# A change to a kernel

A Trainium2 kernel in raw Bass. Each change is traced through the code before it is run; then its result is given, and at the end why.

## The inputs

From the reference program:

~~~python
D_MODEL = 2048
BATCH = 1
SEQ = 512
DEPTH = 2
MIX_WIDTH = D_MODEL
EPS = 1e-6
BLOCK = 128
NEG = -1e30
SWA_WIDTH = MIX_WIDTH // 2
SWA_HEAD_DIM = 64
SWA_Q_HEADS = SWA_WIDTH // SWA_HEAD_DIM
SWA_KV_HEADS = 2
SWA_GROUP = SWA_Q_HEADS // SWA_KV_HEADS
WINDOW = 128
MLA_WIDTH = MIX_WIDTH - SWA_WIDTH
MLA_V_DIM = 128
MLA_HEADS = MLA_WIDTH // MLA_V_DIM
MLA_NOPE_DIM = 128
MLA_ROPE_DIM = 64
MLA_QK_DIM = MLA_NOPE_DIM + MLA_ROPE_DIM
Q_LORA_RANK = 384
KV_LORA_RANK = 256
ROPE_THETA = 10000.0
A_Q = SWA_Q_HEADS * SWA_HEAD_DIM
A_KV = SWA_KV_HEADS * SWA_HEAD_DIM
A_GATE = SWA_WIDTH
B_GATE = MLA_WIDTH
IN_WIDTH = A_Q + 2 * A_KV + A_GATE + Q_LORA_RANK + KV_LORA_RANK + MLA_ROPE_DIM + B_GATE
DEPTH_2 = 1
N_META = 16
SB_HEADS = 8
SB_HEAD_DIM = D_MODEL // 16
SB_WIDTH = SB_HEADS * SB_HEAD_DIM
POOL_WINDOWS = (2, 4, 8, 16)
POOL_GROUPS = len(POOL_WINDOWS)
POOL_WIDTH = D_MODEL // 2
POOL_GROUP_DIM = POOL_WIDTH // POOL_GROUPS
Q_BLOCK = 128
RMS_EPS = 1e-6
def setup_inputs(seed=0):
    out = dict(first_inputs(seed))
    for name, value in second_inputs(seed + 1).items():
        if name != "x":
            out[name + "_2"] = value
    return out
def setup_inputs(seed=0):
    import zlib
    import numpy as np
    out = dict(_drawn_inputs(seed))
    spreads = {}
    factors = {'attn_norm_g': 6.916,
     'swa_sinks': 3.745,
     'q_a_norm_g': 8.0,
     'kv_a_norm_g': 8.0,
     'meta_tokens_2': 4.388,
     'norm_gain_2': 5.622,
     'final_gain_2': 2.845}
    for name, (base, spread) in spreads.items():
        noise = np.random.default_rng([zlib.crc32(name.encode()), seed]).standard_normal(out[name].shape)
        drawn = base * np.exp(spread * noise) if base else spread * noise
        out[name] = __import__('jax').numpy.asarray(drawn.astype(out[name].dtype))
    for name, factor in factors.items():
        out[name] = (out[name] * factor).astype(out[name].dtype)
    return out
~~~

## The kernel

This version passes the check below. Parts that the changes do not touch are left out, as marked.

~~~python
from contextlib import ExitStack
import concourse.bass as bass
from concourse import mybir
import numpy as np
P = 128
D = 2048
T = 512
KT = D // P
NB = T // P
META = 16
TM = T + META
SWA_GROUPS = 4
MLA_HEADS = 8
ROPE = 64
SB_HEADS = 8
POOL_WINDOWS = (2, 4, 8, 16)
EPS = 1e-6
RAW = 2
RING = 3
MASKED = -1e30
SWA_SCALE = 64.0 ** -0.5
MLA_SCALE = 192.0 ** -0.5
SB_SCALE = 128.0 ** -0.5
C_KA, C_GA, C_CQ, C_CKV, C_KR, C_GB = 1024, 1280, 2304, 2688, 2944, 3008
C2_U, C2_GP, C2_MA, C2_MP = 4096, 5120, 6144, 8192
ALU = mybir.AluOpType
ACT = mybir.ActivationFunctionType
F32 = mybir.dt.float32
F32R = mybir.dt.float32r
AX_X = mybir.AxisListType.X
SCORE_AT = {"swa": (0, 128, 384, 640), "mla": (0, 128, 384, 768), "sb": (0, 144, 416, 816)}
PT_AT = {"swa": (0, 256, 512, 768), "mla": (0, 512, 896, 1152), "sb": (0, 512, 896, 1152)}
PT_COLS = {"swa": 896, "mla": 1280, "sb": 1280}
SB_COLS = 1344
OUT_ORDER = list(range(KT - 4, KT)) + list(range(KT - 4))
EARLY_READS = {"mla0": range(5), "mla1": range(2), "swa": (0, 1), "sb": (0, 1, 2)}
def plan_groups():
    groups = []
    def group(kind, l, i, ktiles, outs, **more):
        groups.append({**dict(kind=kind, l=l, i=i, chunks=[ktiles[a:a + 2] for a in range(0, len(ktiles), 2)],
                              outs=outs, banks=(0, 1, 2, 3)), **more})
    full = list(range(KT))
    for l in range(2):
        group("cq", l, 0, full, ["cq0", "cq1", "cq2", "kr"])
        group("ckv", l, 0, full, ["ckv0", "ckv1", "k", "v"])
        for i in range(SWA_GROUPS):
            group("swa", l, i, full, ["q0", "q1", "g0", "g1"])
        for i in range(2):
            group("gb", l, i, full, ["g0", "g1", "g2", "g3"])
        for h in range(0, MLA_HEADS, 2):
            group("mla0", l, h // 2, [], ["qn", "qr both", "kn", "v both, half the tokens", "v, other half"],
                  banks=(0, 1, 2, 3, 0))
            group("mla1", l, h // 2, [], ["qn", "kn"], banks=(2, 3))
# ... lines 54 to 65 left out
def plan_steps():
# ... lines 67 to 70 left out
    def chunk(g, what, kts):
        chunks.append((g, what, kts))
        return len(chunks) - 1
    def later(gap, *step):
        rank = {"values": 1, "hi": 2, "output": 2, "read": 3, "mla_norm": 4, "gate_log": 5}.get(step[0], 0)
        waiting.append((slot[0] + gap, rank, number[0], step))
        number[0] += 1
    def product(n, a, m, first, last):
        kind = groups[n]["kind"]
        steps.append(("mm", n, a, m, first, last))
        if last and m in EARLY_READS.get(kind, ()):
            if kind in ("mla0", "mla1"):
                if m < 3:
                    steps.append(("hi", n, m))
                else:
                    later(5 - m, "hi", n, m)
            lag = {1: 1, 3: 3, 4: 2}.get(m) if kind == "mla0" else None
            if lag is None:
                steps.append(("read", n, m))
            else:
                later(lag, "read", n, m)
        slot[0] += 1
        for item in sorted(w for w in waiting if w[0] <= slot[0]):
            steps.append(item[3])
            waiting.remove(item)
    def head(kind, l, h, e, gaps):
        j = len(heads)
        heads.append(dict(kind=kind, l=l, h=h, e=e, j=j))
        for gap, name in gaps:
            later(gap, name, j)
# ... lines 101 to 108 left out
    for n, g in enumerate(groups):
        kind, l, i = g["kind"], g["l"], g["i"]
        if kind == "cq" or (kind == "sb" and i == 0):
            later(26 if n == 0 else 12, "sum_x", l)
        if kind in ("mla0", "mla1"):
            queries, others = {"mla0": ((0, 1), (2, 3, 4)), "mla1": ((0,), (1,))}[kind]
            a = chunk(n, "q_b", [0, 1])
            for m in queries:
                product(n, a, m, True, False)
            a = chunk(n, "q_b", [2])
            for m in queries:
                product(n, a, m, False, True)
            a = chunk(n, "kv_b", [0, 1])
            for m in others:
                product(n, a, m, True, True)
        else:
            last = len(g["chunks"]) - 1
            for c, kts in enumerate(g["chunks"]):
                a = chunk(n, kind, kts)
                for m in range(4):
                    product(n, a, m, c == 0, c == last)
                if kind in ("sb", "pool"):
                    steps.append(("meta", n, a, c))
                if kind == "gb" and i == 1 and c == 2:
                    steps.append(("fetch_latents", l, a))
                if kind == "mix" and i == 7 and c < 7:
                    steps.append(("fetch_merged", a, c))
                if kind == "wo" and c == 5:
                    steps.append(("x_fetch", n))
                if c == 4 and ((kind == "pool" and i > 0) or (kind == "mix" and i == 0)):
                    t = i - 1 if kind == "pool" else 3
                    a = chunk(n, "pool_w", [t])
                    steps.append(("pool_mix", a, t))
        if kind not in ("mla0", "mla1"):
            steps.append(("evac", n))
        if kind == "cq":
            later(9, "norm_latent", l, 0)
        if kind == "ckv":
            later(8, "norm_latent", l, 1)
            later(22, "swa_values", l)
        if kind == "swa":
            for k in range(4):
# ... lines 151 to 158 left out
        if kind in ("sb", "pool"):
# ... lines 160 to 164 left out
        if kind == "pool":
            later(4, "pool", n)
        if kind in ("swa", "gb", "sb", "pool", "mix"):
            at = (4, 7, 10) if kind == "swa" else (2, 4, 6)
            for k in range(4 if kind == "gb" and i == 1 else 1):
                if kind == "gb" and i == 1:
                    at = ((4, 7, 9), (11, 13, 15), (22, 28, 30), (32, 38, 40))[k]
                for gap, name in zip(at, ("gate_log", "gate_min", "gate_mul")):
# ... lines 173 to 176 left out
    for at, step in enumerate(steps):
        ordered.append(step)
        c = step[2] if step[0] in ("mm", "meta") else step[1] if step[0] == "pool_mix" else None
        if c is not None:
            behind = [s for s in steps[at + 1:at + 60] if s[0] in ("mm", "meta") and s[2] == c]
            if not behind and c + RING < len(chunks):
# ... lines 183 to 186 left out
def hybrid_program(nc, a, out):
# ... lines 188 to 205 left out
        elif step[0] == "pool_mix":
            done += 2
            chunk_done[step[1]] = done
    group_done = {}
    for c, (gi, what, kts) in enumerate(chunks):
        if what != "pool_w":
            group_done[gi] = chunk_done[c]
    def tile(kind, l, i, m):
        return tile_no[group_at[kind, l, i], m]
    banks_scored, banks_turned, ys = 0, 0, 0
    for h in heads:
        h["score0"], h["turn0"], h["y0"] = banks_scored, banks_turned, ys
        banks_scored += {"swa": 2, "mla": 3, "sb": 3}[h["kind"]]
        banks_turned += {"swa": 2, "mla": 3, "sb": 4}[h["kind"]]
        ys += 0 if h["kind"] == "swa" and h["e"] == 0 else 1
    first_sb = next(h["j"] for h in heads if h["kind"] == "sb")
    y_count = {(h["kind"], h["l"], h["h"]): h["y0"] + 1 for h in heads}
    x_scr = [nc.dram_tensor(f"x_scr{l}", (D, T), F32, kind="Internal").ap() for l in range(2)]
    latent_scr = nc.dram_tensor("latent_scr", (2, P, 6 * 2 * T), F32, kind="Internal").ap()
    merged_scr = nc.dram_tensor("merged_scr", (KT, P, 2 * T), F32, kind="Internal").ap()
    with ExitStack() as ctx:
        def sb(name, shape, dt=F32):
            return ctx.enter_context(nc.sbuf_tensor(name, shape, dt))
        def sem(name):
            return ctx.enter_context(nc.semaphore(name))
        act_in = sb("act_in", [P, KT, 2, T], F32R)
        mixed = sb("mixed", [P, KT, 2, T], F32R)
        meta_in = sb("meta_in", [P, KT, 2, META], F32R)
        w_raw = sb("w_raw", [P, RAW, 2, T])
        w_hi = sb("w_hi", [P, RING, 2, T], F32R)
        w_lo = sb("w_lo", [P, RING, 2, T], F32R)
        pt = sb("pt", [P, 2, 1280], F32R)
        probs = sb("probs", [P, SB_COLS])
        probs2 = sb("probs2", [P, SB_COLS])
        buf = sb("buf", [P, 4, T])
        tmp, gate = buf[:, 0:2, :], buf[:, 2:4, :]
        r_x = sb("r_x", [P, T])
# ... lines 243 to 254 left out
        delta = sb("delta", [P, 3 * P])
        ident_r = sb("ident_r", [P, P], F32R)
        causal_r = sb("causal_r", [P, P], F32R)
        strict_r = sb("strict_r", [P, P], F32R)
        gains = sb("gains", [P, 114])
        sinks = sb("sinks", [P, 2, 16])
        sinks8 = sb("sinks8", [P, 2, 16])
        stat = sb("stat", [P, 8, NB])
        bank = [ctx.enter_context(nc.psum_tensor(f"bank{i}", [P, T], F32)) for i in range(4)]
        work = [ctx.enter_context(nc.psum_tensor(f"work{i}", [P, T], F32)) for i in range(3)]
        o_bank = ctx.enter_context(nc.psum_tensor("o_bank", [P, T], F32))
        G_ATTN = (0, 16)
        G_NORM2, G_FINAL1, G_FINAL2, G_BOTH = 32, 48, 64, 80
        G_LATENT = ((96, 99), (101, 104))
        G_POOL = 106
        a_flat = act_in[:, :, :, :].rearrange("p k s t -> p (k s t)")
        def latent(i):
            return act_in[:, i, :, :]
        kr_mla = act_in[:, 5, :, :]
        def qn_mla(h):
            return act_in[:, 6 + h % 2, :, :]
        def kn_mla(h):
            return act_in[:, 8 + h % 2, :, :]
        def qr_mla(pair):
            return act_in[:, 10 + pair % 2, :, :]
        def v_mla(pair):
            at = (12 + 2 * (pair % 2)) * 2 * T
            return a_flat[:, at:at + 4 * T].rearrange("p (s b c) -> p s b c", s=2, b=NB)
        def mla_dst(g, m):
            if g["kind"] == "mla1":
                return (qn_mla, kn_mla)[m](1)
            if m < 3:
                return (qn_mla(0), qr_mla(g["i"]), kn_mla(0))[m]
            return v_mla(g["i"])[:, :, 2 * (m - 3):2 * (m - 3) + 2, :].rearrange("p s b c -> p s (b c)")
        y_flat = mixed[:, 8:16, :, :].rearrange("p k s t -> p (k s t)")
        k_swa = y_flat[:, 6144:7168].rearrange("p (s t) -> p s t", s=2)
        v_swa = y_flat[:, 0:1536].rearrange("p (s b c) -> p s b c", s=2, b=NB)
        k_sb = y_flat[:, 0:2 * TM].rearrange("p (s t) -> p s t", s=2)
        q_sb = y_flat[:, 1056:2080].rearrange("p (s t) -> p s t", s=2)
        v_sb = y_flat[:, 2080:3104].rearrange("p (s b c) -> p s b c", s=2, b=NB)
        vm_sb = y_flat[0:META, 3104:3360].rearrange("p (s c) -> p s c", s=2)
        ptm_sb = y_flat[0:META, 3360:4384].rearrange("p (s t) -> p s t", s=2)
        merged = pt[:, :, :].rearrange("p s t -> p (s t)")[:, 0:2048].rearrange("p (k s t) -> p k s t", k=2, s=2)
        pooled = merged
        def x_slot(m):
            return (probs, probs2)[m % 4 // 2][:, T * (m % 2):T * (m % 2) + T]
        def root_buf(n):
            return gate[:, 1, 0:META] if n == META else probs2[:, T:T + n]
        causal, strict = gate[:, 0, 0:P], gate[:, 0, P:2 * P]
        meta = gate[:, 0, 2 * P:2 * P + KT * META].rearrange("p (k t) -> p k t", k=KT)
        def gate_views(gi, part):
            kind = groups[gi]["kind"]
            if kind == "sb":
                return [(gate[:, 0:1, :], tmp[:, 0:1, :])]
            if kind == "gb" and groups[gi]["i"] == 1:
                return [(buf[:, part:part + 1, :], (acc, acc2, sq, r_x)[part][:, :].unsqueeze(1))]
            if kind in ("mix", "gb"):
                return [(buf[:, 2 * k:2 * k + 2, :], mix_gate(k)) for k in range(2)]
            return [(gate[:, :, :], tmp[:, :, :])]
        def mix_gate(k):
            return (probs, probs2)[k][:, 0:2 * T].rearrange("p (k t) -> p k t", k=2)
        raw_landed = [sem(f"raw_landed{i}") for i in range(RAW)]
        hi_ready = sem("hi_ready")
        lo_ready = sem("lo_ready")
# ... lines 319 to 347 left out
        lat_saved = sem("lat_saved")
        lat_fetched = sem("lat_fetched")
# ... lines 350 to 355 left out
        const_ready = sem("const_ready")
        merged_saved = sem("merged_saved")
        merged_back = [sem(f"merged_back{k}") for k in range(7)]
        pool_ready = sem("pool_ready")
        pool_done = sem("pool_done")
        stored = [sem(f"stored{i}") for i in range(4)]
        out_ready = sem("out_ready")
        x_sq = sem("x_sq")
        sum_read = sem("sum_read")
        block = ctx.enter_context(nc.Block())
        def score_bank(kind, i):
            if kind == "sb":
                return (work[1][:, 0:128], work[1][:, 128:384], work[2][:, 0:384], work[1][:, :])[i]
            return (work[0][:, 0:128], work[0][:, 128:384], work[1][:, 0:384], work[2][:, :])[i]
        def turn_bank(kind, b):
            return work[((1, 2, 1) if kind == "sb" else (1, 2, 0))[b]]
        def turn_banks(kind, name):
            return {"swa": (0, 1), "mla": (0, 1, 2), "sb": (0, 1) if name == "transpose" else (2,)}[kind]
        LATENTS = 6 * 2 * T
        const_loads = [(a["ident"], ident[:, :]), (a["ones"], ones[:, :]),
                       (a["delta"], delta[:, :]), (a["cos"], cos[:, :]), (a["sin"], sin[:, :]),
                       (a["causal"], causal), (a["strict"], strict),
                       (a["swa_sinks"].rearrange("(o l) h -> o (l h)", o=1).to_broadcast([P, 32]),
                        sinks[:, :, :].rearrange("p l h -> p (l h)")),
                       (a["metaT"].rearrange("(k p) t -> p k t", p=P), meta)]
        N_CONST = len(const_loads)
        def sq_count(k):
            return k + max(0, min(k - 2 * KT, KT))
        def x_source(l, m):
            src = a["xT"] if l == 0 else x_scr[l - 1]
            return src[m * P:(m + 1) * P, :]
        def pieces(c):
            gi, what, kts = chunks[c]
            g = groups[gi]
            l, i = g["l"], g["i"]
            nk, k0 = len(kts), kts[0]
            def rows(w, c0, width):
                return w[k0 * P:(k0 + nk) * P, c0:c0 + width].rearrange("(k p) c -> p k c", p=P)
            if what == "q_b":
                w, c0 = a["w_q_b"][l], 384 * i
                if g["kind"] == "mla1":
                    return [((0, 128), rows(w, c0 + 192, 128))]
                return [((0, 192), rows(w, c0, 192)), ((192, 256), rows(w, c0 + 320, 64))]
            if what == "kv_b":
                w, c0 = a["w_kv_b"][l], 512 * i
                if g["kind"] == "mla1":
                    return [((0, 128), rows(w, c0 + 256, 128))]
                return [((0, 256), rows(w, c0, 256)), ((256, 384), rows(w, c0 + 384, 128))]
            if what == "pool_w":
                return [((0, 256), a["pool_w_2"][0, kts[0]].rearrange("(k p) c -> p k c", p=P))]
            if what == "cq":
                w = a["w_in"][l]
                return [((0, 384), rows(w, C_CQ, 384)), ((384, 448), rows(w, C_KR, 64)),
                        ((448, 512), rows(w, C_KR, 64))]
            if what == "ckv":
                w = a["w_in"][l]
                return [((0, 256), rows(w, C_CKV, 256)), ((256, 512), rows(w, C_KA, 256))]
            if what == "swa":
                w = a["w_in"][l]
                return [((0, 128), rows(w, 128 * i, 128)), ((128, 256), rows(w, 512 + 128 * i, 128)),
                        ((256, 384), rows(w, C_GA + 128 * i, 128)),
                        ((384, 512), rows(w, C_GA + 512 + 128 * i, 128))]
            if what == "gb":
                return [((0, 512), rows(a["w_in"][l], C_GB + 512 * i, 512))]
            if what == "sb":
                w = a["w_in_2"][0]
                return [((128 * m, 128 * m + 128), rows(w, 1024 * m + 128 * i, 128)) for m in range(4)]
            if what == "pool":
                w = a["w_in_2"][0]
                return [((0, 256), rows(w, C2_U + 256 * i, 256)), ((256, 512), rows(w, C2_GP + 256 * i, 256))]
            if what == "mix":
                w = a["w_in_2"][0]
                return [((0, 256), rows(w, C2_MA + 256 * i, 256)), ((256, 512), rows(w, C2_MP + 256 * i, 256))]
            if what == "up":
                return [((0, 256), rows(a["w_attn_up_2"][0], 256 * i, 256)),
                        ((256, 512), rows(a["w_pool_up_2"][0], 256 * i, 256))]
            w = a["w_out"][l] if l < 2 else a["w_out_2"][0]
            if l == 2 or k0 >= 8:
                return [((0, 512), rows(w, 512 * i, 512))]
            return [((0, 512, 64 * e),
                     w[512 * e + 64 * k0:512 * e + 64 * k0 + 128, 512 * i:512 * i + 512]
                     .rearrange("(k p) c -> p k c", p=64)) for e in range(2)]
        def width(c):
            what = chunks[c][1]
            if groups[chunks[c][0]]["kind"] == "mla1":
                return 128
            return {"q_b": 256, "kv_b": 384, "pool_w": 256}.get(what, 512)
        def n_k(c):
            return 2 if chunks[c][1] == "pool_w" else len(chunks[c][2])
# ... lines 445 to 449 left out
        def _(sp):
            x_reads = [0]
            def load_x(l, m):
                k = x_reads[0]
                if k >= 4:
                    sp.wait_ge(x_read, k - 3)
                if l > 0:
                    sp.wait_ge(x_saved[m % 4], 16 * (KT // 4 * (l - 1) + m // 4 + 1))
                sp.dma_start(x_slot(m), x_source(l, m)).then_inc(x_landed[m % 4], 16)
                x_reads[0] += 1
            sp.dma_start(gains[:, :], a["gains"]).then_inc(gains_in, 16)
            def load_chunk(c):
                if c >= RAW:
                    sp.wait_ge(lo_ready, c - RAW + 1)
                nk = n_k(c)
                for at, src in pieces(c):
                    dst = w_raw[:, c % RAW, 0:nk, at[0]:at[1]]
                    if len(at) == 3:
                        dst = w_raw[at[2]:at[2] + 64, c % RAW, 0:nk, at[0]:at[1]]
                    sp.dma_start(dst, src).then_inc(raw_landed[c % RAW], 16)
            for step in steps:
# ... lines 471 to 486 left out
                elif step[0] == "fetch_latents":
                    l, c = step[1:]
                    sp.wait_ge(mm_done, chunk_done[c])
                    sp.wait_ge(lat_saved, 16 * (l + 1))
                    sp.dma_start(a_flat[:, 0:LATENTS].bitcast(F32), latent_scr[l]).then_inc(lat_fetched, 16)
                elif step[0] == "fetch_merged":
                    c, k = step[1:]
# ... lines 494 to 504 left out
        def _(act):
            seq, asks, asked_gates = [0], [0], [0]
            def link(ins):
                ins.then_inc(s_seq, 1)
                seq[0] += 1
                act.wait_ge(s_seq, seq[0])
            def asked():
                asks[0] += 1
                act.wait_ge(to_act, asks[0])
            def root_of(n, src):
                asked()
                act.activation(root_buf(n), src[:, 0:n], ACT.Sqrt).then_inc(from_act, 1)
                nc.scalar.preload_act_table_set("natural_log_exp_and_others")
# ... lines 518 to 535 left out
            def split_hi(c):
                act.wait_ge(raw_landed[c % RAW], landed_count[c])
                if c >= RING:
                    act.wait_ge(mm_done, chunk_done[c - RING])
                nk, w = n_k(c), width(c)
                src, dst = w_raw[:, c % RAW, 0:nk, 0:w], w_hi[:, c % RING, 0:nk, 0:w]
                if chunks[c][1] == "swa":
                    src = src.rearrange("p k (x a j c) -> p (k x) a j c", x=2, a=2, j=2)
                    dst = dst.rearrange("p k (x j a c) -> p (k x) a j c", x=2, a=2, j=2)
                    act.activation(dst[:, :, 0], src[:, :, 0], ACT.Copy)
                    src, dst = src[:, :, 1], dst[:, :, 1]
                act.activation(dst, src, ACT.Copy).then_inc(hi_ready, 1)
# ... lines 548 to 569 left out
            for step in steps:
# ... lines 571 to 587 left out
                elif name == "norm_latent":
# ... lines 589 to 592 left out
                    act.wait_ge(latents_ready, l + 1)
                    act.dma_start(latent_scr[l], y_flat[:, 0:LATENTS].bitcast(F32)).then_inc(lat_saved, 16)
                elif name == "evac":
                    g = groups[step[1]]
# ... lines 597 to 661 left out
        def _(pool):
            for c in range(len(chunks)):
# ... lines 664 to 668 left out
                if chunks[c][1] == "swa":
# ... lines 670 to 673 left out
                    raw, hi, lo = raw[:, :, 1], hi[:, :, 1], lo[:, :, 1]
                nc.gpsimd.tensor_tensor(lo, raw, hi, ALU.subtract).then_inc(lo_ready, 1)
        @block.tensor
        def _(pe):
            sums, metas, folds = [0], [0], [0]
            def three(dst, lhs, rhs, start, stop, skip=False):
                pe.matmul(dst, lhs[0], rhs[0], start=start, stop=False, skip_group_check=skip)
                pe.matmul(dst, lhs[0], rhs[1], start=False, stop=False, skip_group_check=skip)
                return pe.matmul(dst, lhs[1], rhs[0], start=False, stop=stop, skip_group_check=skip)
            def partition_sum(src, n):
                pe.wait_ge(sum_in, sums[0] + 1)
                if sums[0] > 0:
                    pe.wait_ge(sum_read, sums[0])
                pe.matmul(work[1][:, 0:n], ones[:, :], src, start=True, stop=True).then_inc(sum_out, 1)
                sums[0] += 1
            def wait_operands(gi, m, kt):
# ... lines 690 to 709 left out
            def product(gi, c, m, first, last):
                g = groups[gi]
                kind, l, i = g["kind"], g["l"], g["i"]
                what, kts = chunks[c][1:]
                if first and bank_before[gi, m] is not None:
                    pe.wait_ge(bank_free, bank_before[gi, m] + 1)
                pe.wait_ge(lo_ready, c + 1)
                hi, lo = w_hi[:, c % RING], w_lo[:, c % RING]
                for kk, kt in enumerate(kts):
                    wait_operands(gi, m, kt)
                    start, stop = first and kk == 0, last and kk == len(kts) - 1
                    if kind == "mla0" and m >= 3:
                        x = latent(3 + kt)
                        for b in range(2):
                            tokens = slice((2 * (m - 3) + b) * P, (2 * (m - 3) + b + 1) * P)
                            ins = three(bank[g["banks"][m]][:, 256 * b:256 * b + 256], (x[:, 0, tokens], x[:, 1, tokens]),
                                        (hi[:, kk, 128:384], lo[:, kk, 128:384]),
                                        start and b == 0, stop and b == 1, skip=True)
                        continue
                    if kind in ("mla0", "mla1"):
                        cols = (128, 256) if kind == "mla0" and m == 1 else (0, 128)
                        x = latent(kt if what == "q_b" else 3 + kt)
                    else:
                        cols = (128 * m, 128 * m + 128)
                        if kind == "up":
                            x = mixed[:, kt + 8 * (m // 2)]
                        elif kind == "wo" and l < 2:
                            x = mixed[:, kt]
                        else:
                            x = act_in[:, kt]
                    ins = three(bank[g["banks"][m]][:, :],
                                (hi[:, kk, cols[0]:cols[1]], lo[:, kk, cols[0]:cols[1]]),
                                (x[:, 0, :], x[:, 1, :]), start, stop)
                ins.then_inc(mm_done, 1)
# ... lines 744 to 758 left out
            def y_before(g):
                return heads[first_sb + g["i"]]["y0"] if g["kind"] == "sb" else ys
            def scores_free(h):
                if h["turn0"]:
                    pe.wait_ge(pt_lo, h["turn0"])
                pe.wait_ge(sum_read, sums[0])
            for step in steps:
# ... lines 766 to 770 left out
                elif name == "meta_fold":
# ... lines 772 to 778 left out
                    for m in range(2):
                        block_m = meta_out[:, P * m:P * m + P]
                        if g["kind"] == "sb" and m == 1:
                            ins = pe.matmul(o_bank[0:META, P:2 * P], fold[:, :], block_m, start=True, stop=True)
                        else:
                            ins = pe.matmul(o_bank[:, META * m:META * m + META], block_m, fold[:, :],
                                            start=True, stop=True)
                    ins.then_inc(folded, 1)
                elif name == "constants":
# ... lines 788 to 803 left out
                elif name == "swa_scores":
# ... lines 805 to 808 left out
                    pe.wait_ge(tile_ready, tile("swa", h["l"], t // 2, t % 2) + 1)
                    rows = slice(64 * e, 64 * e + 64)
                    for i in range(NB):
                        k0 = max(0, (i - 1) * P)
                        w = (i + 1) * P - k0
                        dst = (work[0][:, 0:128], work[0][:, 128:384], work[1][:, 0:256], work[1][:, 256:512])[i]
                        q = mixed[rows, t, :, i * P:(i + 1) * P]
                        k = k_swa[rows, :, k0:k0 + w]
                        ins = three(dst, (q[:, 0], q[:, 1]), (k[:, 0], k[:, 1]), True, True)
                        if i % 2:
                            ins.then_inc(scored, 1)
                elif name in ("mla_scores", "sb_scores", "sb_scores2"):
# ... lines 821 to 829 left out
                    if sbk:
                        pe.wait_ge(v_ready, 2 + h["h"] + 1)
                        pe.wait_ge(meta_kv_ready, h["h"] + 1)
                    if name == "sb_scores2":
                        pe.wait_ge(scores_read, h["h"] + 1)
                    for i in {"mla_scores": range(NB), "sb_scores": range(3), "sb_scores2": (3,)}[name]:
                        w = (i + 1) * P
                        dst = score_bank(h["kind"], i)
                        blk = slice(i * P, (i + 1) * P)
                        mask = (strict_r if sbk else causal_r)[:, :]
                        if sbk:
                            q, k = q_sb[:, :, blk], k_sb[:, :, META:META + w]
                            pe.matmul(dst, q[:, 0], k[:, 0], start=True, stop=False)
                            pe.matmul(dst[:, w - P:w], ident_r[:, :], mask, start=False, stop=False)
                            pe.matmul(dst, q[:, 0], k[:, 1], start=False, stop=False)
                            ins = pe.matmul(dst, q[:, 1], k[:, 0], start=False, stop=True)
                        else:
                            qn, kn = qn_mla(h["h"]), kn_mla(h["h"])
                            e = ROPE * (h["h"] % 2)
                            qr, kr = qr_mla(h["h"] // 2)[e:e + ROPE], kr_mla[e:e + ROPE]
                            three(dst, (qn[:, 0, blk], qn[:, 1, blk]), (kn[:, 0, 0:w], kn[:, 1, 0:w]), True, False)
                            pe.matmul(dst[:, w - P:w], ident_r[:, :], mask, start=False, stop=False)
                            ins = three(dst, (qr[:, 0, blk], qr[:, 1, blk]), (kr[:, 0, 0:w], kr[:, 1, 0:w]),
                                        False, True)
                        if sbk and i == 1:
                            for b in range(NB):
                                qb = slice(b * P, (b + 1) * P)
                                ins = three(work[1][:, 384 + META * b:384 + META * (b + 1)],
                                            (q_sb[:, 0, qb], q_sb[:, 1, qb]),
                                            (k_sb[:, 0, 0:META], k_sb[:, 1, 0:META]), True, True)
                        if i:
                            ins.then_inc(scored, 1)
                elif name == "sb_values":
                    h = heads[step[1]]
                    scores_free(h)
                    pe.wait_ge(tile_ready, tile("sb", 2, h["h"], 2) + 1)
                    for b in range(NB):
                        ins = pe.transpose(work[1][:, b * P:(b + 1) * P], gate[:, 1, b * P:(b + 1) * P], ident[:, :])
                    ins.then_inc(v_turned, 1)
                elif name in ("transpose", "transpose2"):
                    h = heads[step[1]]
                    kind = h["kind"]
# ... lines 872 to 894 left out
                elif name == "values":
# ... lines 896 to 904 left out
                    if kind == "sb":
                        pe.wait_ge(v_ready, 2 + h["h"] + 1)
                        three(o_bank[:, :], (vm_sb[:, 0], vm_sb[:, 1]), (ptm_sb[:, 0], ptm_sb[:, 1]), True, False,
                              skip=True)
                    for j in range(NB):
                        at = PT_AT[kind][j]
# ... lines 911 to 915 left out
                        else:
                            v = v_sb[:, :, j, :]
                        ins = three(o_bank[:, j * P:j * P + w], (v[:, 0], v[:, 1]),
                                    (pt[:, 0, at:at + w], pt[:, 1, at:at + w]),
                                    j == 0 and h["e"] == 0 and kind != "sb", j == NB - 1, skip=True)
                    ins.then_inc(pv_done, 1)
                elif name == "pool_mix":
# ... lines 923 to 929 left out
                    for m in range(2):
                        for kk in range(2):
                            cols = slice(128 * m, 128 * m + 128)
                            ins = three(work[1 + m][:, :], (w_hi[:, c % RING, kk, cols], w_lo[:, c % RING, kk, cols]),
                                        (pooled[:, kk, 0], pooled[:, kk, 1]), kk == 0, kk == 1)
                        ins.then_inc(mm_done, 1)
# ... lines 936 to 938 left out
        def _(v):
            seq, got, sums, metas, vts, gates, his = [0], [0], [0], [0], [0], [0], [0]
            def link(ins):
                ins.then_inc(v_seq, 1)
                seq[0] += 1
                v.wait_ge(v_seq, seq[0])
            def ask(ins):
                ins.then_inc(to_act, 1)
            def answer():
                got[0] += 1
                v.wait_ge(from_act, got[0])
            def split(dst, src):
                link(v.tensor_copy(dst[:, 0], src))
                return v.tensor_tensor(dst[:, 1], src, dst[:, 0].bitcast(F32), ALU.subtract)
            def inverse_root(m, n):
                root = root_buf(n)
                signal(to_act)
                answer()
                link(v.reciprocal(root, root))
                link(v.tensor_tensor(m, m, root, ALU.mult))
                link(v.tensor_tensor(m, m, root, ALU.mult))
                link(v.tensor_scalar(m, m, -0.5, 1.5, ALU.mult, ALU.add))
                link(v.tensor_tensor(m, m, root, ALU.mult))
            def read_sum(dst, width, n=T):
                v.wait_ge(sum_out, sums[0] + 1)
                v.tensor_scalar(dst, work[1][:, 0:n], 1.0 / width, EPS, ALU.mult, ALU.add).then_inc(sum_read, 1)
                sums[0] += 1
                v.wait_ge(sum_read, sums[0])
                inverse_root(dst, n)
            def full(gi, m):
                v.wait_ge(mm_done, tile_done[gi, m])
            def write_rotated(dst, swapped, c):
                link(v.tensor_tensor(swapped, swapped, sin[:, :], ALU.mult))
                link(v.tensor_tensor(c, c, swapped, ALU.add))
                link(split(dst, c))
            def gate_answer():
                gates[0] += 1
                v.wait_ge(gate_out, gates[0])
            def add_square(first, dst, k_sq):
                v.wait_ge(x_squared, k_sq + 1)
                if first:
                    v.tensor_copy(dst, sq[:, :]).then_inc(x_sq, 1)
                else:
                    v.tensor_tensor(dst, dst, sq[:, :], ALU.add).then_inc(x_sq, 1)
                v.wait_ge(x_sq, k_sq + 1)
            def lo_of_x(l, m, src, k):
                gcol = (G_ATTN[0], G_ATTN[1], G_BOTH)[l + 1] + m
                v.wait_ge(x_hi, k + 1)
                return v.scalar_tensor_tensor(act_in[:, m, 1, :], src, gains[:, gcol:gcol + 1],
                                              act_in[:, m, 0, :].bitcast(F32), ALU.mult, ALU.subtract)
            def evac_x(gi, g):
                l, i = g["l"], g["i"]
                for mm in range(4):
# ... lines 992 to 1009 left out
                if l == 2:
                    add_square(False, acc[:, :], sq_count(k))
                for mm in range(4):
                    m, k = 4 * i + mm, KT * (l + 1) + 4 * i + mm
# ... lines 1014 to 1016 left out
                    elif i < 3:
                        link(split(mixed[:, m], buf[:, mm, :]))
                    if l == 1:
                        add_square(m == 0, acc2[:, :], sq_count(k) + 1)
                    signal(tile_ready)
            def signal(s):
                v.sem_inc(s, 1)
            def evac(gi):
# ... lines 1025 to 1029 left out
                def scaled(m, dst):
                    full(gi, m)
                    v.tensor_tensor(dst, bank[m][:, :], r_x[:, :], ALU.mult).then_inc(bank_free, 1)
                def bank_read(m):
                    v.wait_ge(bank_free, tile_no[gi, m] + 1)
# ... lines 1035 to 1037 left out
                if kind == "cq":
                    dsts = (probs[:, 0:T], probs[:, T:2 * T], probs2[:, 0:T])
                    for m in range(3):
                        scaled(m, dsts[m])
                    kr, swapped = probs2[:, T:2 * T], tmp[:, 0, :]
                    scaled(3, kr)
                    bank_read(3)
                    link(v.tensor_tensor(acc2[:, :], dsts[0], dsts[0], ALU.mult))
                    for m in (1, 2):
                        link(v.tensor_tensor(sq[:, :], dsts[m], dsts[m], ALU.mult))
                        ins = v.tensor_tensor(acc2[:, :], acc2[:, :], sq[:, :], ALU.add)
                        if m == 1:
                            link(ins)
                    ins.then_inc(sum_in, 1)
                    for p0 in range(0, P, 32):
                        q0 = p0 ^ 32
                        ins = v.tensor_copy(swapped[p0:p0 + 32, :], kr[q0:q0 + 32, :])
                    link(ins)
                    link(v.tensor_tensor(kr, kr, cos[:, :], ALU.mult))
                    write_rotated(y_flat[:, 5 * 2 * T:6 * 2 * T].rearrange("p (s t) -> p s t", s=2),
                                  swapped, kr)
                elif kind == "ckv":
                    for m in range(2):
                        scaled(m, probs[:, T * m:T * m + T])
                    scaled(2, tmp[:, 0, :])
                    scaled(3, gate[:, 0, :])
                    bank_read(3)
                    link(v.tensor_tensor(acc2[:, :], probs[:, 0:T], probs[:, 0:T], ALU.mult))
                    link(v.tensor_tensor(sq[:, :], probs[:, T:2 * T], probs[:, T:2 * T], ALU.mult))
                    v.tensor_tensor(acc2[:, :], acc2[:, :], sq[:, :], ALU.add).then_inc(sum_in, 1)
                    link(split(k_swa, tmp[:, 0, :]))
                elif kind == "swa":
                    for m in range(2):
                        scaled(2 + m, gate[:, m, :])
                    bank_read(3)
                    signal(tile_ready)
                    signal(tile_ready)
                    signal(gate_in)
                    return
                elif kind == "gb":
                    for m in range(4):
                        scaled(m, buf[:, m, :])
# ... lines 1080 to 1101 left out
                elif kind == "up":
# ... lines 1103 to 1106 left out
                        s = mix_gate(m // 2)[:, m % 2, :]
                        v.tensor_tensor(s, bank[m][:, :], s, ALU.mult).then_inc(bank_free, 1)
                    bank_read(3)
                    for m in range(2):
                        cols = slice(T * m, T * m + T)
                        link(v.tensor_tensor(probs[:, cols], probs[:, cols], probs2[:, cols], ALU.add))
                        link(split(act_in[:, 14 + m] if i == 7 else merged[:, m], probs[:, cols]))
                for m in range(4):
                    signal(tile_ready)
            def read_mla(gi, m):
                g = groups[gi]
                src, dst = bank[g["banks"][m]], mla_dst(g, m)
                his[0] += 1
                v.wait_ge(mla_hi, his[0])
                if g["kind"] == "mla0" and m == 1:
                    c, swapped = probs2[:, 0:T], probs2[:, T:2 * T]
                    v.tensor_tensor(c, src[:, :], cos[:, :], ALU.mult).then_inc(bank_free, 1)
                    v.wait_ge(bank_free, tile_no[gi, m] + 1)
                    write_rotated(dst, swapped, c)
                else:
                    v.tensor_tensor(dst[:, 1], src[:, :], dst[:, 0].bitcast(F32), ALU.subtract).then_inc(bank_free, 1)
                    v.wait_ge(bank_free, tile_no[gi, m] + 1)
                signal(tile_ready)
            def read(gi, m):
                g = groups[gi]
                kind, i = g["kind"], g["i"]
                if kind in ("mla0", "mla1"):
                    read_mla(gi, m)
                    return
                if kind == "sb" and i == 0 and m == 0:
                    for s in range(4):
                        v.wait_ge(x_saved[s], 16 * (KT // 4) * 2)
                full(gi, m)
                dst = gate[:, 1, :] if m == 2 else tmp[:, m, :]
                v.tensor_tensor(dst, bank[m][:, :], r_x[:, :], ALU.mult).then_inc(bank_free, 1)
                v.wait_ge(bank_free, tile_no[gi, m] + 1)
                if m < 2:
                    hi_lo = mixed[:, 2 * i + m] if kind == "swa" else (q_sb, k_sb[:, :, META:TM])[m]
                    link(split(hi_lo, dst))
                signal(tile_ready)
            def read_meta(gi):
                v.wait_ge(mm_done, group_done[gi])
                if metas[0] > 0:
                    v.wait_ge(folded, metas[0])
                v.tensor_copy(meta_out[:, :], work[0][0:2 * META, 0:256]).then_inc(meta_read, 1)
                metas[0] += 1
                v.wait_ge(meta_read, metas[0])
            def pool_group(gi):
# ... lines 1155 to 1159 left out
                for m in range(2):
# ... lines 1161 to 1169 left out
                    link(v.scalar_tensor_tensor(less, window[cur][:, META:TM], 1.0 / w, u[:, META:TM],
                                                ALU.mult, ALU.subtract))
                    link(split(pooled[:, m], less))
                signal(pool_ready)
            v.wait_ge(gains_in, 16)
            v.tensor_tensor(gains[:, G_BOTH:G_BOTH + KT], gains[:, G_FINAL1:G_FINAL1 + KT],
                            gains[:, G_NORM2:G_NORM2 + KT], ALU.mult).then_inc(const_ready, 1)
            for step in steps:
# ... lines 1178 to 1183 left out
                elif name == "constants":
                    v.wait_ge(const_in, 16 * N_CONST)
                    link(v.tensor_scalar(sinks8[:, :, :], sinks[:, :, :], 1.0 / SWA_SCALE, None, ALU.mult))
                elif name == "sum_meta":
                    work_m = tmp[:, 0, 0:KT * META].rearrange("p (k t) -> p k t", k=KT)
# ... lines 1189 to 1197 left out
                    link(v.tensor_tensor(fold[:, :], fold[:, :], r_meta[0:2 * META, :], ALU.mult))
                    link(v.tensor_tensor(meta_in[:, :, 1, :], work_m, meta_in[:, :, 0, :].bitcast(F32), ALU.subtract))
                elif name == "read":
                    read(*step[1:])
                elif name == "gate_min":
                    gate_answer()
                    for x, b in gate_views(*step[1:]):
                        ins = v.scalar_tensor_tensor(b, x, 0.0, b, ALU.min, ALU.subtract)
                    ins.then_inc(gate_in, 1)
                elif name == "gate_mul":
                    gate_answer()
                    g = groups[step[1]]
                    for n, (x, b) in enumerate(gate_views(*step[1:])):
                        if g["kind"] == "pool":
                            for m in range(2):
                                col = G_POOL + 2 * g["i"] + m
                                link(v.scalar_tensor_tensor(x[:, m, :], x[:, m, :], gains[:, col:col + 1],
                                                            b[:, m, :], ALU.mult, ALU.mult))
                        elif g["kind"] == "gb":
                            w = 1 if g["i"] == 1 else 2
                            at = 8 + 4 * g["i"] + 2 * n + step[2]
# ... lines 1219 to 1267 left out
                elif name == "meta_kv":
# ... lines 1269 to 1271 left out
                    v.tensor_tensor(vm_sb[:, 1], o_bank[0:META, P:2 * P], vm_sb[:, 0].bitcast(F32),
                                    ALU.subtract).then_inc(fold_read, 1)
                    v.wait_ge(fold_read, metas[0])
                    signal(meta_kv_ready)
# ... lines 1276 to 1343 left out
                elif name in ("transpose", "transpose2"):
                    h = heads[step[1]]
                    kind = h["kind"]
                    for b in turn_banks(kind, name):
                        lo, hi_ = T * b, min(T * b + T, PT_COLS[kind])
                        v.wait_ge(pt_hi, h["turn0"] + b + 1)
                        v.tensor_tensor(pt[:, 1, lo:hi_], turn_bank(kind, b)[:, 0:hi_ - lo],
                                        pt[:, 0, lo:hi_].bitcast(F32), ALU.subtract).then_inc(pt_lo, 1)
                    if name == "transpose2":
                        v.wait_ge(pt_hi, h["turn0"] + 4)
                        v.tensor_tensor(ptm_sb[:, 1, :], o_bank[0:META, :], ptm_sb[:, 0, :].bitcast(F32),
                                        ALU.subtract).then_inc(pt_lo, 1)
                elif name == "output" or (name == "values" and heads[step[1]]["kind"] != "mla"):
                    h = heads[step[1]]
# ... lines 1358 to 1389 left out
def kernel(**inputs):
# ... lines 1391 to 1395 left out
    def columns(v):
        return _np.asarray(v).reshape(-1, P).T
# ... lines 1398 to 1423 left out
    a = {n: nc.dram_tensor(f"in_{n}", v.shape, _mybir.dt.from_np(v.dtype), kind="ExternalInput").ap()
         for n, v in arrays.items()}
    out = nc.dram_tensor("outT", (D, T), _mybir.dt.float32, kind="ExternalOutput").ap()
# ... lines 1427 to 1430 left out
~~~

## The check

Each version is built for the chip and then run in the instruction-level simulator with its race detector on. The run must end, and the outputs must be finite and agree with the reference within bounds. A version can fail by a data race, a semaphore race, a deadlock, NaN or inf, wrong values, a read of memory that it has not written, or a refusal by the build. The simulator fills memory that was never written with NaN and refuses most reads of bytes that still belong to an earlier tile.

## Change 1, to the kernel above

~~~diff
--- before.py
+++ after.py
@@ -129,7 +129,7 @@
                     product(n, a, m, c == 0, c == last)
                 if kind in ("sb", "pool"):
                     steps.append(("meta", n, a, c))
-                if kind == "gb" and i == 1 and c == 2:
+                if kind == "gb" and i == 1 and c == 3:
                     steps.append(("fetch_latents", l, a))
                 if kind == "mix" and i == 7 and c < 7:
                     steps.append(("fetch_merged", a, c))
@@ -221,7 +221,7 @@
     first_sb = next(h["j"] for h in heads if h["kind"] == "sb")
     y_count = {(h["kind"], h["l"], h["h"]): h["y0"] + 1 for h in heads}
     x_scr = [nc.dram_tensor(f"x_scr{l}", (D, T), F32, kind="Internal").ap() for l in range(2)]
-    latent_scr = nc.dram_tensor("latent_scr", (2, P, 6 * 2 * T), F32, kind="Internal").ap()
+    latent_scr = nc.dram_tensor("latent_scr", (2, P, 13 * T), F32, kind="Internal").ap()
     merged_scr = nc.dram_tensor("merged_scr", (KT, P, 2 * T), F32, kind="Internal").ap()
     with ExitStack() as ctx:
         def sb(name, shape, dt=F32):
@@ -270,13 +270,13 @@
         a_flat = act_in[:, :, :, :].rearrange("p k s t -> p (k s t)")
         def latent(i):
             return act_in[:, i, :, :]
-        kr_mla = act_in[:, 5, :, :]
+        kr_hi, kr_lo = act_in[:, 5, 0, :], (act_in[:, 5, 1, :], act_in[:, 6, 0, :])
         def qn_mla(h):
-            return act_in[:, 6 + h % 2, :, :]
+            return act_in[:, 7 + h % 2, :, :]
         def kn_mla(h):
-            return act_in[:, 8 + h % 2, :, :]
-        def qr_mla(pair):
-            return act_in[:, 10 + pair % 2, :, :]
+            return act_in[:, 9 + h % 2, :, :]
+        def qr_mla(e):
+            return act_in[:, 11, e, :]
         def v_mla(pair):
             at = (12 + 2 * (pair % 2)) * 2 * T
             return a_flat[:, at:at + 4 * T].rearrange("p (s b c) -> p s b c", s=2, b=NB)
@@ -284,10 +284,11 @@
             if g["kind"] == "mla1":
                 return (qn_mla, kn_mla)[m](1)
             if m < 3:
-                return (qn_mla(0), qr_mla(g["i"]), kn_mla(0))[m]
+                return (qn_mla(0), None, kn_mla(0))[m]
             return v_mla(g["i"])[:, :, 2 * (m - 3):2 * (m - 3) + 2, :].rearrange("p s b c -> p s (b c)")
         y_flat = mixed[:, 8:16, :, :].rearrange("p k s t -> p (k s t)")
-        k_swa = y_flat[:, 6144:7168].rearrange("p (s t) -> p s t", s=2)
+        kr_new = y_flat[:, 5 * 2 * T:5 * 2 * T + 3 * T].rearrange("p (n t) -> p n t", n=3)
+        k_swa = y_flat[:, 7168:8192].rearrange("p (s t) -> p s t", s=2)
         v_swa = y_flat[:, 0:1536].rearrange("p (s b c) -> p s b c", s=2, b=NB)
         k_sb = y_flat[:, 0:2 * TM].rearrange("p (s t) -> p s t", s=2)
         q_sb = y_flat[:, 1056:2080].rearrange("p (s t) -> p s t", s=2)
@@ -371,7 +372,7 @@
             return work[((1, 2, 1) if kind == "sb" else (1, 2, 0))[b]]
         def turn_banks(kind, name):
             return {"swa": (0, 1), "mla": (0, 1, 2), "sb": (0, 1) if name == "transpose" else (2,)}[kind]
-        LATENTS = 6 * 2 * T
+        LATENTS = 13 * T
         const_loads = [(a["ident"], ident[:, :]), (a["ones"], ones[:, :]),
                        (a["delta"], delta[:, :]), (a["cos"], cos[:, :]), (a["sin"], sin[:, :]),
                        (a["causal"], causal), (a["strict"], strict),
@@ -845,12 +846,11 @@
                             ins = pe.matmul(dst, q[:, 1], k[:, 0], start=False, stop=True)
                         else:
                             qn, kn = qn_mla(h["h"]), kn_mla(h["h"])
-                            e = ROPE * (h["h"] % 2)
-                            qr, kr = qr_mla(h["h"] // 2)[e:e + ROPE], kr_mla[e:e + ROPE]
+                            e = h["h"] % 2
                             three(dst, (qn[:, 0, blk], qn[:, 1, blk]), (kn[:, 0, 0:w], kn[:, 1, 0:w]), True, False)
                             pe.matmul(dst[:, w - P:w], ident_r[:, :], mask, start=False, stop=False)
-                            ins = three(dst, (qr[:, 0, blk], qr[:, 1, blk]), (kr[:, 0, 0:w], kr[:, 1, 0:w]),
-                                        False, True)
+                            pe.matmul(dst, qr_mla(e)[:, blk], kr_hi[:, 0:w], start=False, stop=False)
+                            ins = pe.matmul(dst, qr_mla(e)[:, blk], kr_lo[e][:, 0:w], start=False, stop=True)
                         if sbk and i == 1:
                             for b in range(NB):
                                 qb = slice(b * P, (b + 1) * P)
@@ -967,10 +967,9 @@
                 inverse_root(dst, n)
             def full(gi, m):
                 v.wait_ge(mm_done, tile_done[gi, m])
-            def write_rotated(dst, swapped, c):
+            def rotate(swapped, c):
                 link(v.tensor_tensor(swapped, swapped, sin[:, :], ALU.mult))
                 link(v.tensor_tensor(c, c, swapped, ALU.add))
-                link(split(dst, c))
             def gate_answer():
                 gates[0] += 1
                 v.wait_ge(gate_out, gates[0])
@@ -1054,8 +1053,15 @@
                         ins = v.tensor_copy(swapped[p0:p0 + 32, :], kr[q0:q0 + 32, :])
                     link(ins)
                     link(v.tensor_tensor(kr, kr, cos[:, :], ALU.mult))
-                    write_rotated(y_flat[:, 5 * 2 * T:6 * 2 * T].rearrange("p (s t) -> p s t", s=2),
-                                  swapped, kr)
+                    rotate(swapped, kr)
+                    v.memset(kr_new[ROPE:P, 1, :].bitcast(F32), 0.0)
+                    v.memset(kr_new[0:ROPE, 2, :].bitcast(F32), 0.0)
+                    link(v.tensor_copy(kr_new[:, 0, :], kr))
+                    for e in range(2):
+                        rows = slice(ROPE * e, ROPE * e + ROPE)
+                        ins = v.tensor_tensor(kr_new[rows, 1 + e, :], kr[rows, :],
+                                              kr_new[rows, 0, :].bitcast(F32), ALU.subtract)
+                    link(ins)
                 elif kind == "ckv":
                     for m in range(2):
                         scaled(m, probs[:, T * m:T * m + T])
@@ -1122,7 +1128,15 @@
                     c, swapped = probs2[:, 0:T], probs2[:, T:2 * T]
                     v.tensor_tensor(c, src[:, :], cos[:, :], ALU.mult).then_inc(bank_free, 1)
                     v.wait_ge(bank_free, tile_no[gi, m] + 1)
-                    write_rotated(dst, swapped, c)
+                    rotate(swapped, c)
+                    for e in range(2):
+                        ins = v.tensor_copy(qr_mla(e)[ROPE * e:ROPE * e + ROPE, :], c[ROPE * e:ROPE * e + ROPE, :])
+                    link(ins)
+                    for e in range(2):
+                        own, other = slice(ROPE * e, ROPE * e + ROPE), slice(ROPE * (1 - e), ROPE * (1 - e) + ROPE)
+                        ins = v.tensor_tensor(qr_mla(e)[other, :], c[own, :], qr_mla(e)[own, :].bitcast(F32),
+                                              ALU.subtract)
+                    link(ins)
                 else:
                     v.tensor_tensor(dst[:, 1], src[:, :], dst[:, 0].bitcast(F32), ALU.subtract).then_inc(bank_free, 1)
                     v.wait_ge(bank_free, tile_no[gi, m] + 1)
~~~

### Trace

1. Hunks in order.
   - `plan_steps`: the `fetch_latents` trigger moves from chunk 2 to chunk 3 of the second `gb` group.
   - `latent_scr` and `LATENTS`: 6144 to 6656 columns per partition.
   - `kr_mla` becomes `kr_hi` and `kr_lo[e]`. `qn` moves to act_in tiles 7, 8, `kn` to 9, 10, and `qr` to tile 11, indexed by e instead of pair. `mla_dst` returns None for m = 1.
   - `kr_new` covers y_flat 5120:6656, and `k_swa` moves from 6144:7168 to 7168:8192.
   - `mla_scores`: three half-height rope matmuls become two full-height ones.
   - `write_rotated` becomes `rotate` without the split. The `cq` evacuation and `read_mla` write their own hi and lo.

2. Does the new arithmetic equal the old? The old sum was q_hi·k_hi + q_hi·k_lo + q_lo·k_hi over 64 rows.
   - For e = 0, `qr_mla(0)` holds hi in rows 0–63 (the copy) and lo in rows 64–127 (the subtract into `other`).
   - `cq` loads `C_KR` into columns 384:448 and 448:512, so key rows 0–63 and 64–127 come from the same weights. The 128-row product with `kr_hi` gives q_hi·k_hi + q_lo·k_hi.
   - `kr_lo[0]` has lo in rows 0–63 and zero in 64–127, which gives q_hi·k_lo and no lo·lo term. For e = 1 the halves swap.
   - `pieces` puts the even head's rope at columns 128:192 and the odd head's at 192:256, matching `own`. This needs `cos`/`sin` to repeat per half, as the former per-head 64-row slices of both operands also required. The three terms are equal.

3. Do the addresses survive the round trip? `kr_new` n = 0, 1, 2 start at 5120, 5632 and 6144.
   - After the fetch into `a_flat[:, 0:6656]`, column 5120 is `act_in[:,5,0]`, 5632 is `act_in[:,5,1]` and 6144 is `act_in[:,6,0]`. These are `kr_hi`, `kr_lo[0]` and `kr_lo[1]`.
   - The DRAM row is 13·512 = 6656 on both DMAs. y_flat has 8192 columns, so `k_swa` ends exactly at the tensor's end.

4. Is every byte of `kr_new` written before the save? Slot 0 is copied whole. Slot 1 gets lo in rows 0–63 and zero in 64–127; slot 2 is the mirror. The regions are disjoint. The subtracts read slot 0 after `link(v.tensor_copy(kr_new[:, 0, :], kr))`. The ACT save waits `latents_ready`, a later stage that needs the sum started by this evacuation and then the `ckv` group; the signal's own line is left out. VectorE runs as a FIFO, and the final `link(ins)` holds until the last write. No NaN source appears here.

5. Can the fetch overwrite x still in use? It now touches tile 6. Chunk 3 of a full group holds kts 6, 7, and SP waits `chunk_done[c]` for that chunk, so the four products on tiles 0–6 have finished in this last `gb` group. The Trainium skill states that MATMULs start and complete in program order, so earlier groups are also done. With the old chunk 2 only tiles 0–5 would have been covered, so the moved trigger is needed and sufficient. Chunks 4–6 have load steps placed after the last uses of chunks 1–3, ahead of the fetch step, so SP's wait blocks no load needed to finish chunk 3: no cycle.

6. Does `k_swa` in mixed tile 15 meet another user? Old tile 14 and new tile 15 are both targets of the second `gb` group: `at = 8 + 4 * g["i"] + 2 * n + step[2]` gives 12 + part. Part 2 has its multiply at gap 30 and part 3 at gap 40, so the new place is reused later. In layer 1, the `cq` and `ckv` evacuations wait on their own `mm_done`, behind layer 0's `wo` products in PE order. The first half of tile 14 now holds `kr_new`. Its gate write is ten slots later than tile 12's, whose bytes were already in the saved latent range. The store line of that gate is left out.

7. Are the new DVE operands legal? `qr_mla(e)[other]` takes two inputs that both start at `own` (0 or 64) and writes at 64 or 0. Both inputs start in one quadrant, so the Trainium skill's cross-quadrant input hazard does not apply. Output on another partition start is a form the `swapped[p0]` from `kr[q0]` copies already use. Memsets go through an fp32 bitcast over SBUF.

8. Are the unlinked pairs in `read_mla` ordered? The copies for e = 0 and e = 1 write disjoint rows, and `link(ins)` waits on the second. The first is ahead of it in a strict FIFO. The two subtracts write rows disjoint from the hi rows. `signal(tile_ready)` follows their link, so PE scores see complete data.

9. Does None from `mla_dst` break anything? `read_mla` uses `dst` only in its else branch. ACT's `hi` step for m = 1 lies in left-out lines; the printed consumer expects it to fill `swapped` in probs2, not `dst`.

10. Is single-buffering `qr` a write-after-read race? Formerly pair p+1 wrote tile 10 or 11 opposite pair p. Now its m = 1 read rewrites both e slots of tile 11, while head 1 of pair p may still have scores to run.
    - Let s be the slot after `mla1`. The next `mla0` issues m0, m1, m0, m1, so tile m = 1 ends at the fourth product, and `later(1)` releases its read at s + 4 with rank 3.
    - If head 1's `mla_scores` has a gap of 3 or less, its matmuls precede the fourth product on PE. The DVE write waits `mla_hi`; the ACT wait behind that is left out, but ACT must have the finished bank to read it. In-order PE completion then closes the race.
    - At a gap of 4, scores (rank 0) come ahead of the read in step order, and closure would rest on the DVE's own score handling.
    - Beyond that, the scores would read the next pair's queries.

11. What bounds that gap? `qn_mla(1)` and `kn_mla(1)` are rewritten only in the next `mla1`, so they do not force it. The pair takes 7 + 3 = 10 slots, about five per head, and head 1's operands are read right after `mla1`'s last product, so early scores are natural. The gap table is in the left-out part of `plan_steps`. No printed line shows an overlap, and none fully excludes it.

12. Do next-layer writes hit live tiles? `act_in` is rewritten by `wo` evacuation, whose products need every MLA head's y in mixed 8–15, hence all the scores. Tiles 5, 6 and 11 are dead by then.

13. Weighing: arithmetic, addresses, the fetch guard and initialisation all close. The riskiest access is the DVE write of `qr_mla(e)` against the previous pair's head 1 scores. It is closed by `v.wait_ge(mla_hi, his[0])` together with in-order matmul completion, provided the scores are placed early. A pass is expected; a data race on tile 11 is the main alternative.

Verdict before the run: it passes the check (chance of passing: 69 in 100).

### Result

The version passed the check. It also gave the right result on a Trainium2 chip.

## Why change 1 passed

A near version failed with a data race:

~~~text
RaceCondition: Single-core race (core 0)
WRITE(act_in) without proper synchronization with prior op READ(act_in) which is PE instruction #1939, but this WRITE is only synchronized with PE instructions through #1920. The current op is SDMA packets on HWDGE queue of SP (qSPDynamicHW) engines 0,1,2,3,4,5,6,7,8,9,10,11,12,13,14,15 (#208 on engine 0).
Prior Instruction I-8180 :  PE Matmult wait:S[lo_ready]>=60 out=[dt.float32@bank3_set:[[512, 128], [1, 512]]] in=[dt.float32r@act_in_set+6144:[[16384, 128], [1, 512]], dt.float32r@w_hi_set+2432:[[3072, 128], [1, 128]]] start_tensor_calc=False stop_tensor_calc=False tile_size=(128, 128) tile_position=(0, 0) 
[cut]
~~~

From that version to this one:

~~~diff
--- before.py
+++ after.py
@@ -130,5 +130,5 @@
                 if kind in ("sb", "pool"):
                     steps.append(("meta", n, a, c))
-                if kind == "gb" and i == 1 and c == 2:
+                if kind == "gb" and i == 1 and c == 3:
                     steps.append(("fetch_latents", l, a))
                 if kind == "mix" and i == 7 and c < 7:
~~~

The place that could most easily have broken is the larger latent fetch. With `LATENTS = 13 * T` (6656 columns) the DMA into `a_flat[:, 0:LATENTS]` also fills columns 6144 to 6655, `act_in[:, 6, 0, :]`, the new `kr_lo[1]`. The second `gb` group of that layer still reads tile 6 as x in its chunk 3, which holds kts 6 and 7. SP issues the fetch after `sp.wait_ge(mm_done, chunk_done[c])`, so c must be at least chunk 3: the changed `c == 3`.

The near version differs only by `c == 2`, which covers tiles 0 to 5. The message gives the rest: the prior read is `act_in_set+6144`, which is tile 6, half 0, with `lo_ready` at least 60. Eight chunks of `cq`, eight of `ckv`, 32 of `swa` and eight of the first `gb` make 56, so chunk 59 is chunk 3 of the second `gb` group in layer 0. `w_hi_set+2432` is slot 2, column 384, and with bank3 that is m = 3. The SP write, likely this fetch, was ordered with PE only through #1920 against #1939.

The rule is the code's wait, checked by the simulator; the Trainium skill adds that MATMULs complete in program order.

The trace in hindsight. The forecast was right. Step 5 decided it: it found that chunk 2 covers tiles 0 to 5 and that chunk 3 is needed, which the near version's race confirms. The final weighing named another access as riskiest.

Step 6 is false: "ten slots later than tile 12's". Tile 12 is part 0 with its multiply at gap 9 and tile 14 is part 2 at gap 30, so 21 slots.

Steps 10 and 11 left the single `qr_mla` tile open because the head gaps are in left-out lines. The pass settles that the simulator saw no race there, and the chip run gave the right result; the deciding gap itself stays unprinted. Steps 4, 6 and 9 also touched left-out lines.

To carry over. When a DMA into a tensor still being read is lengthened, divide its new last column by the tile size and check that the wait before it covers the last matmul reading that tile.
